# A change to a kernel

A Trainium2 kernel in raw Bass. Each change is traced through the code before it is run; then its result is given, and at the end why.

## The inputs

From the reference program:

~~~python
D_MODEL = 1024
BATCH = 1
SEQ = 1024
DEPTH = 1
HEAD_DIM = 64
FOX_HEADS = 8
SWA_HEADS = 8
SWA_KV_HEADS = 2
SWA_GROUP = SWA_HEADS // SWA_KV_HEADS
MIX_WIDTH = (FOX_HEADS + SWA_HEADS) * HEAD_DIM
Q_BLOCK = 128
WINDOW = 128
FOX_Q_W = FOX_HEADS * HEAD_DIM
FOX_K_W = FOX_HEADS * HEAD_DIM
FOX_V_W = FOX_HEADS * HEAD_DIM
FOX_F_W = FOX_HEADS
SWA_Q_W = SWA_HEADS * HEAD_DIM
SWA_K_W = SWA_KV_HEADS * HEAD_DIM
SWA_V_W = SWA_KV_HEADS * HEAD_DIM
IN_WIDTH = FOX_Q_W + FOX_K_W + FOX_V_W + FOX_F_W + SWA_Q_W + SWA_K_W + SWA_V_W
PEER_HEADS = 8
PEER_QUERY_DIM = 256
PEER_HALF = PEER_QUERY_DIM // 2
N_KEYS = 128
N_EXPERTS = N_KEYS * N_KEYS
PEER_TOPK = 16
PEER_CHUNK = 128
N_MOD = 6
RMS_EPS = 1e-6
NEG_INF = -1e30
kernel_name = "hymba_fox_swa_peer_block"
_drawn_inputs = setup_inputs
def setup_inputs(seed: int = 0) -> dict:
    key = jax.random.key(seed)
    ks = jax.random.split(key, 16)
    D = D_MODEL
    nrm = jax.random.normal
    f32 = jnp.float32
    return {
        "x": nrm(ks[0], (BATCH, SEQ, D), f32),
        "c": nrm(ks[1], (BATCH, D), f32),
        "w_ada": nrm(ks[2], (DEPTH, D, N_MOD * D), f32) * (0.5 * D ** -0.5),
        "b_ada": nrm(ks[3], (DEPTH, N_MOD * D), f32) * 0.1,
        "g_pre_mix": 1.0 + 0.05 * nrm(ks[4], (DEPTH, D), f32),
        "g_post_mix": 1.0 + 0.05 * nrm(ks[5], (DEPTH, D), f32),
        "g_pre_ffn": 1.0 + 0.05 * nrm(ks[6], (DEPTH, D), f32),
        "g_post_ffn": 1.0 + 0.05 * nrm(ks[7], (DEPTH, D), f32),
        "w_in": nrm(ks[8], (DEPTH, D, IN_WIDTH), f32) * D ** -0.5,
        "b_fgate": 3.0 + 0.5 * nrm(ks[9], (DEPTH, FOX_HEADS), f32),
        "swa_sinks": 0.5 * nrm(ks[10], (DEPTH, SWA_HEADS), f32),
        "w_out": nrm(ks[11], (DEPTH, MIX_WIDTH, D), f32) * MIX_WIDTH ** -0.5,
        "w_query": nrm(ks[12], (DEPTH, D, PEER_HEADS * PEER_QUERY_DIM), f32) * D ** -0.5,
        "sub_keys": nrm(ks[13], (DEPTH, PEER_HEADS, 2, N_KEYS, PEER_HALF), f32) * PEER_HALF ** -0.5,
        "w_u": nrm(ks[14], (DEPTH, N_EXPERTS, D), f32) * D ** -0.5,
        "w_v": nrm(ks[15], (DEPTH, N_EXPERTS, D), f32) * D ** -0.5,
    }
def setup_inputs(seed=0):
    import zlib
    import numpy as np
    out = dict(_drawn_inputs(seed))
    spreads = {}
    factors = {'g_post_ffn': 4.009}
    for name, (base, spread) in spreads.items():
        noise = np.random.default_rng([zlib.crc32(name.encode()), seed]).standard_normal(out[name].shape)
        drawn = base * np.exp(spread * noise) if base else spread * noise
        out[name] = __import__('jax').numpy.asarray(drawn.astype(out[name].dtype))
    for name, factor in factors.items():
        out[name] = (out[name] * factor).astype(out[name].dtype)
    return out
~~~

## The kernel

This version passes the check below. Parts that the changes do not touch are left out, as marked.

~~~python
from contextlib import ExitStack
import numpy as np
import concourse.bass as bass
from concourse import mybir
F32 = mybir.dt.float32
F16 = mybir.dt.float16
U32 = mybir.dt.uint32
ALU = mybir.AluOpType
ACT = mybir.ActivationFunctionType
AX_X = mybir.AxisListType.X
P = 128
BANK = 512
D = 1024
T = 1024
KD = D // P
TT = T // P
N_MOD = 6
HD = 64
FOX_H, SWA_H, SWA_KV = 8, 8, 2
# ... lines 20 to 27 left out
V_W = (FOX_H + SWA_KV) * HD
PH = 8
NG = 2 * PH
NK = 128
# ... lines 32 to 34 left out
NBLK = N_EXP // P
GT = 2
TD = T - GT * P
GQ = GT * SLOTS
# ... lines 39 to 44 left out
SCALE = HD ** -0.5
S_H = 16.0
S_U = 64.0
S_A = 64.0
S_V = 64.0
def ctx_tools(nc, ctx):
    def sb(name, shape, dt=F32):
        return ctx.enter_context(nc.sbuf_tensor(name, shape, dt))
    def ps(name, shape, dt=F32):
        return ctx.enter_context(nc.psum_tensor(name, shape, dt))
    def sem(name):
        s = ctx.enter_context(nc.semaphore(name))
        ctx.callback(nc.sync.sem_clear, s)
        return s
    return sb, ps, sem
def turns(eng, count, body):
    body(0)
    with eng.Fori(1, count) as i:
        body(i)
def behind(eng, sem, value):
    if not isinstance(value, int) or value > 0:
        eng.wait_ge(sem, value)
class Chain:
    def __init__(self, eng, sem, start=0, waited=None):
        self.eng, self.sem, self.n, self.start, self.waited = eng, sem, 0, start, waited
    def wait(self, ins):
        ins.then_inc(self.sem, 1)
        self.n += 1
        self.eng.wait_ge(self.sem, self.start + self.n)
    def wait_alone(self, ins):
        self.wait(ins)
        self.eng.sem_inc(self.waited, 1)
# ... lines 77 to 83 stand in the diff
        c_silu = sb("c_silu", [P, KD])
# ... lines 85 to 172 stand in the diff
            dve.wait_ge(root_made, 1)
            ch.wait(nc.vector.reciprocal(inv[:, :], root[:, :]))
            dve.wait_ge(var_made, 1)
            ch.wait(nc.vector.tensor_tensor(tmp[:, :], inv[:, :], inv[:, :], ALU.mult))
# ... lines 177 to 209 stand in the diff
        sb, ps, sem = ctx_tools(nc, ctx)
        RING = 2
        w = sb("w_ring", [P, RING, KD, P])
        w_hi, w_lo = sb("w_hi", [P, RING, KD, P], F16), sb("w_lo", [P, RING, KD, P], F16)
        VF_W = V_W + FOX_H
        wv = sb("wv", [P, KD, VF_W])
        wv_hi, wv_lo = sb("wv_hi", [P, KD, VF_W], F16), sb("wv_lo", [P, KD, VF_W], F16)
        wide = sb("qk_rows", [P, 2, T])
        vals = sb("v_rows", [P, 2, V_W])
# ... lines 219 to 222 left out
        acc = [ps(f"in_ps{i}", [P, 2, BANK]) for i in range(2)]
        acc_v = [ps(f"in_psv{i}", [P, 2, BANK]) for i in range(2)]
        w_in = [sem(f"i_w{i}") for i in range(RING)]
        wv_in, small_in, f_steps = sem("i_wv"), sem("i_small"), sem("i_f")
        hi_made, lo_made, vhi_made, vlo_made = sem("i_hi"), sem("i_lo"), sem("i_vhi"), sem("i_vlo")
        made, taken, v_made, v_taken = sem("i_made"), sem("i_taken"), sem("i_vmade"), sem("i_vtaken")
        stored = [sem(f"i_st{i}") for i in range(2)]
        v_stored = [sem(f"i_vst{i}") for i in range(2)]
        f_act, f_stored = sem("i_fact"), sem("i_fst")
        block = ctx.enter_context(nc.Block())
        w_view = dram["w_in"][0].rearrange("(k p) n -> p k n", p=P)
        tiles = [(j * P, SCALE if j < 4 else 1.0, scratch["qk_fox"][2 * j:2 * j + 2, 0:HD, :]) for j in range(8)]
        tiles += [(COL_SQ + j * P, SCALE if j < 4 else 1.0, scratch["qk_swa"][2 * j:2 * j + 2]) for j in range(5)]
# ... lines 236 to 255 stand in the diff
                for k in range(KD):
                    for wt, h, first, last in ((wv_hi, h_hi, k == 0, False), (wv_hi, h_lo, False, False),
                                               (wv_lo, h_hi, False, k == KD - 1)):
                        mm = nc.tensor.matmul(acc_v[0][0:FOX_H, half, :], wt[:, k, V_W:], h[:, k, cols],
                                              start=first, stop=last)
            mm.then_inc(v_made, 1)
            for t in range(TT):
                pe.wait_ge(v_taken, max(t, 1))
                for lo, hi, half in ((0, BANK, 0), (BANK, V_W, 1)):
                    for k in range(KD):
                        for h, wt, first, last in ((h_hi, wv_hi, k == 0, False), (h_hi, wv_lo, False, False),
                                                   (h_lo, wv_hi, False, k == KD - 1)):
# ... lines 268 to 288 stand in the diff
                    act.wait_ge(made, j - RING + 1)
# ... lines 290 to 295 stand in the diff
            nc.scalar.activation(f_exp[:, :], f_abs[:, :], ACT.Exp, scale=-1.0).then_inc(f_act, 1)
            act.wait_ge(f_act, 2)
            nc.scalar.activation(f_abs[:, :], f_exp[:, :], ACT.Ln, bias=1.0).then_inc(f_act, 1)
            for j in range(NTL):
                act.wait_ge(made, j + 1)
                if j >= 2:
                    act.wait_ge(stored[j % 2], 32 * (j // 2))
                nc.scalar.activation(wide[:, j % 2, :], acc[j % 2][:, :, :].rearrange("p a b -> p (a b)"), ACT.Copy,
                                     scale=tiles[j][1] * DESCALE).then_inc(taken, 1)
                if j + 2 < NTL:
# ... lines 306 to 320 stand in the diff
                                    DESCALE, bias_f[:, 0:1], ALU.mult, ALU.add).then_inc(f_steps, 1)
            dve.wait_ge(f_steps, 1)
            nc.vector.tensor_scalar(f_min[:, :], f_logit[:, :], 0.0, None, ALU.min).then_inc(v_taken, 1)
            nc.vector.memset(f_one[:, :], 1.0).then_inc(f_steps, 1)
            dve.wait_ge(f_act, 3)
            dve.wait_ge(v_taken, 1)
            nc.vector.tensor_tensor(f_min[:, :], f_min[:, :], f_abs[:, :], ALU.subtract).then_inc(f_steps, 1)
            dve.wait_ge(f_steps, 3)
            nc.vector.tensor_tensor_scan(f_sum[:, :], f_one[:, :], f_min[:, :], 0.0, ALU.mult, ALU.add) \
# ... lines 330 to 339 left out
            for j in range(2, NTL):
                split(j)
        @block.gpsimd
        def _(pool):
            pool.wait_ge(f_steps, 5)
            rows = scratch["qk_fox"]
            pool.dma_start(rows[0:FOX_H, HD, :], f_sum[:, :]).then_inc(f_stored, 16)
            pool.dma_start(rows[0:FOX_H, HD + 1, :], f_one[:, :]).then_inc(f_stored, 16)
            pool.dma_start(rows[FOX_H:, HD, :], f_one[:, :]).then_inc(f_stored, 16)
            pool.dma_start(rows[FOX_H:, HD + 1, :], f_neg[:, :]).then_inc(f_stored, 16)
# ... lines 350 to 352 left out
            for j in range(NTL):
                pool.wait_ge(taken, j + 1)
                for head in range(2):
                    pool.dma_start(tiles[j][2][head], wide[head * HD:(head + 1) * HD, j % 2, :]) \
                        .then_inc(stored[j % 2], 16)
def fox_attention(nc, scratch, kept):
    ident, causal = kept["ident"], kept["causal"]
    with ExitStack() as ctx:
        sb, ps, sem = ctx_tools(nc, ctx)
# ... lines 362 to 364 left out
        n_max, row_sum, inv = (sb(f"fx_{n}", [P, 2 * TT]) for n in ("max", "sum", "inv"))
        out = sb("fx_out", [P, 2, TT, HD])
        score = [ps(f"fx_s{i}", [P, 2 * BANK]) for i in range(2)]
        turned = ps("fx_t", [P, 2 * BANK])
# ... lines 369 to 371 left out
        turn_made, turn_kept, mix_made, inv_made, mix_kept = (
            sem(f"fx_{n}") for n in ("turned", "tkept", "mixm", "invm", "mixk"))
        stored = [sem(f"fx_st{i}") for i in range(2)]
        block = ctx.enter_context(nc.Block())
# ... lines 376 to 380 left out
        def _(sp):
            def turn(it):
                for h in range(2):
                    behind(sp, mix_made, it * NU + TT * h)
                    head = it * 2 + h
                    sp.dma_start(q[:, h, :], scratch["qk_fox"][bass.ds(head, 1), :, :].rearrange("h r t -> (h r) t")) \
                        .then_inc(head_in[h], 16)
                    sp.dma_start(k[:, h, :], scratch["qk_fox"][bass.ds(head + FOX_H, 1), :, :]
                                 .rearrange("h r t -> (h r) t")).then_inc(head_in[h], 16)
                    sp.dma_start(v[:, h, :, :], scratch["v"][:, bass.ds(head * HD, HD)]
                                 .rearrange("(b p) d -> p b d", p=P)).then_inc(head_in[h], 16)
            turns(sp, NI, turn)
        @block.tensor
        def _(pe):
            pe.sem_inc(mix_made, TT)
            def turn(it):
                def scores(u):
# ... lines 398 to 401 left out
                    for c in range(0, (i + 1) * P, BANK):
                        w = min(BANK, (i + 1) * P - c)
                        mm = nc.tensor.matmul(score[u % 2][:, c:c + w], q[:, h, i * P:(i + 1) * P],
                                              k[:, h, c:c + w], start=True, stop=True)
                    mm.then_inc(scored, 1)
                def mix(u):
# ... lines 408 to 410 left out
                    for b in range(i + 1):
                        tr = nc.tensor.transpose(turned[:, b * P:(b + 1) * P], prob[:, u % 2, b * P:(b + 1) * P],
                                                 ident[:, :])
                    tr.then_inc(turn_made, 1)
                def weigh(u):
# ... lines 416 to 418 left out
                    for b in range(i + 1):
                        mm = nc.tensor.matmul(mixed[u % 2][:, :], prob_t[:, u % 2, b * P:(b + 1) * P], v[:, h, b, :],
# ... lines 421 to 433 left out
        def _(dve):
            dve.sem_inc(turn_kept, 1)
            dve.sem_inc(mix_kept, 2)
            def turn(it):
# ... lines 438 to 445 left out
                def keep(u):
                    h, i = units[u]
                    dve.wait_ge(turn_made, it * NU + u + 1)
                    dve.wait_ge(mix_made, it * NU + u - 1 + TT)
                    nc.vector.tensor_copy(prob_t[:, u % 2, 0:(i + 1) * P], turned[:, 0:(i + 1) * P]) \
                        .then_inc(turn_kept, 1)
                    nc.vector.reciprocal(inv[:, u:u + 1], row_sum[:, u:u + 1]).then_inc(inv_made, 1)
# ... lines 453 to 471 left out
        def _(act):
            act.sem_inc(probed, 2)
            def turn(it):
                for u, (h, i) in enumerate(units):
                    act.wait_ge(maxed, it * NU + u + 1)
                    if u >= 2:
                        behind(act, inv_made, it * NU + u - 1)
                    else:
                        behind(act, inv_made, it * NU)
                    nc.scalar.activation(prob[:, u % 2, 0:(i + 1) * P], score[u % 2][:, 0:(i + 1) * P], ACT.Exp,
                                         bias=n_max[:, u:u + 1], accum_out=row_sum[:, u:u + 1]).then_inc(probed, 1)
            turns(act, NI, turn)
        @block.gpsimd
        def _(pool):
            def turn(it):
                for h in range(2):
                    pool.wait_ge(mix_kept, it * NU + TT * (h + 1) + 2)
                    pool.dma_start(scratch["mix"][:, bass.ds((it * 2 + h) * HD, HD)].rearrange("(b p) d -> p b d", p=P),
                                   out[:, h, :, :]).then_inc(stored[h], 16)
            turns(pool, NI, turn)
            for h in range(2):
                pool.wait_ge(stored[h], 16 * NI)
def swa_attention(nc, dram, scratch, kept):
    ident = kept["ident"]
    G = SWA_GROUP
    with ExitStack() as ctx:
        sb, ps, sem = ctx_tools(nc, ctx)
# ... lines 499 to 505 left out
        top, n_max, less, sink_exp, row_sum, total, inv = (
            sb(f"sw_{n}", [P, NU, G]) for n in ("top", "max", "less", "sexp", "sum", "tot", "inv"))
        score = [ps(f"sw_s{i}", [P, G, 2 * P]) for i in range(2)]
        turned = ps("sw_t", [P, G, 2 * P])
        mixed = [ps(f"sw_o{i}", [P, G, HD]) for i in range(2)]
        load, scored, biased, tops, maxed, lessed, probed = (
            sem(f"sw_{n}") for n in ("load", "scored", "biased", "tops", "maxed", "lessed", "probed"))
        turn_made, turn_kept, mix_made, totaled, inv_made, mix_kept, stored = (
            sem(f"sw_{n}") for n in ("turned", "tkept", "mixm", "tot", "invm", "mixk", "stored"))
        block = ctx.enter_context(nc.Block())
# ... lines 516 to 521 left out
        def _(sp):
            sp.dma_start(q[:, :, :], scratch["qk_swa"][0:SWA_H].rearrange("h r t -> r h t")).then_inc(load, 16)
            sp.dma_start(k[:, :, :], scratch["qk_swa"][SWA_H:].rearrange("h r t -> r h t")).then_inc(load, 16)
            sp.dma_start(v[:, :, :], scratch["v"][:, FOX_H * HD:].rearrange("(b p) d -> p b d", p=P)).then_inc(load, 16)
            sp.dma_start(bias[:, :, :], dram["swa_bias"]).then_inc(load, 16)
            sp.dma_start(sink[:, :], dram["swa_sinks"][0:1, :].broadcast_to([P, SWA_H])).then_inc(load, 16)
            sp.wait_ge(mix_kept, NU)
            sp.dma_start(scratch["mix"][:, FOX_H * HD:].rearrange("(b p) d -> p b d", p=P),
                         out[:, :, :, :].rearrange("p b h d -> p b (h d)")).then_inc(stored, 16)
            sp.wait_ge(stored, 16)
# ... lines 532 to 542 left out
            def turn(u):
                g, i = units[u]
                pe.wait_ge(probed, (G + 1) * (u + 1))
                if u >= 1:
                    pe.wait_ge(turn_kept, u)
                for n in range(G):
                    for place, b in spans(i):
                        tr = nc.tensor.transpose(turned[:, n, place * P:(place + 1) * P],
                                                 prob[:, u % 2, n, place * P:(place + 1) * P], ident[:, :])
                tr.then_inc(turn_made, 1)
# ... lines 553 to 611 left out
            def keep(u):
                g, i = units[u]
                act.wait_ge(turn_made, u + 1)
                if u >= 2:
                    act.wait_ge(mix_made, u - 1)
                nc.scalar.copy(prob_t[:, u % 2, :, band(i)], turned[:, :, band(i)]).then_inc(turn_kept, 1)
# ... lines 618 to 629 left out
def project_out(nc, dram, scratch, kept, rows, gate2, h_hi, h_lo, h_rows):
    ident, x = kept["ident"], kept["x"]
    gate_row, scale_row, shift_row, gate2_row = rows
    STEPS = TT + 3
    with ExitStack() as ctx:
        sb, ps, sem = ctx_tools(nc, ctx)
        w = sb("wo", [P, 2, D])
        w_hi, w_lo = sb("wo_hi", [P, KD, D], F16), sb("wo_lo", [P, KD, D], F16)
        m = sb("wo_m", [P, 2, D])
        m_hi, m_lo = sb("wo_mhi", [P, 2, D], F16), sb("wo_mlo", [P, 2, D], F16)
        y_row, h, squares = sb("wo_y", [P, 2, D]), sb("wo_h", [P, 2, D]), sb("wo_sq", [P, D])
        sums, var, root, inv, tmp = (sb(f"wo_{n}", [P, STEPS, 2]) for n in ("sum", "var", "root", "inv", "tmp"))
        eps = sb("wo_eps", [P, 2])
        turned, h_turned = ps("wo_t", [P, 2 * BANK]), ps("wo_ht", [P, 2 * BANK])
        acc = [ps(f"wo_y{i}", [P, 2 * BANK]) for i in range(2)]
        w_in, m_in = [sem(f"wo_w{i}") for i in range(2)], [sem(f"wo_m{i}") for i in range(2)]
        whi_made, wlo_made, turn_made, mhi_made, mlo_made, y_made = (
            sem(f"wo_{n}") for n in ("whi", "wlo", "tm", "mhi", "mlo", "ym"))
        consts, y_squared, x_squared, var_made, root_made, step, y_normed, x_made, stored = (
            sem(f"wo_{n}") for n in ("consts", "sqy", "sqx", "var", "root", "step", "yn", "xm", "st"))
        h_made, h_turn, hhi_made, hlo_made = (sem(f"wo_{n}") for n in ("hm", "ht", "hhi", "hlo"))
        block = ctx.enter_context(nc.Block())
# ... lines 652 to 671 left out
            def turn(t):
                pe.wait_ge(m_in[t % 2], 16 * (t // 2 + 1))
                if t >= 1:
                    pe.wait_ge(mlo_made, t)
                for k in range(KD):
                    tr = nc.tensor.transpose(turned[:, k * P:(k + 1) * P], m[:, t % 2, k * P:(k + 1) * P], ident[:, :])
                tr.then_inc(turn_made, 1)
# ... lines 679 to 801 left out
        def _(pool):
            for t in range(TT):
                pool.wait_ge(y_normed, t + 1)
                nc.gpsimd.tensor_tensor(x[:, t, :], x[:, t, :], y_row[:, t % 2, :], ALU.add).then_inc(x_made, 1)
def peer_queries(nc, dram, scratch, h_hi, h_lo):
    with ExitStack() as ctx:
        sb, ps, sem = ctx_tools(nc, ctx)
        w = sb("wq_raw", [P, 2, KD, P])
        w_hi, w_lo = sb("wq_hi", [P, 2, KD, P], F16), sb("wq_lo", [P, 2, KD, P], F16)
        rows = sb("pq_rows", [P, 2, T])
        acc = [ps(f"pq_ps{i}", [P, 2 * BANK]) for i in range(2)]
        w_in = [sem(f"pq_w{i}") for i in range(2)]
        hi_made, lo_made, made, taken = sem("pq_hi"), sem("pq_lo"), sem("pq_made"), sem("pq_taken")
        stored = [sem(f"pq_st{i}") for i in range(2)]
        block = ctx.enter_context(nc.Block())
        w_view = dram["w_query"][0].rearrange("(k p) n -> p k n", p=P)
        NP = NG // 2
        @block.sync
        def _(sp):
            def turn(it):
                for s in range(2):
                    behind(sp, lo_made, it * 2 + s - 1)
                    sp.dma_start(w[:, s], w_view[:, :, bass.ds((it * 2 + s) * P, P)]).then_inc(w_in[s], 16)
            turns(sp, NP, turn)
        @block.scalar
        def _(act):
            def turn(it):
                for s in range(2):
                    act.wait_ge(w_in[s], 16 * it + 16)
                    behind(act, made, it * 2 + s - 1)
                    nc.scalar.activation(w_hi[:, s], w[:, s], ACT.Copy, scale=S_U).then_inc(hi_made, 1)
                    if s == 0 and isinstance(it, int):
                        continue
                    g = it * 2 + s - 1
                    act.wait_ge(made, g + 1)
                    behind(act, stored[1 - s], it * 16 - 16 if s == 0 else it * 16)
                    nc.scalar.activation(rows[:, 1 - s, :], acc[1 - s][:, :], ACT.Copy, scale=1.0 / (S_H * S_U)) \
                        .then_inc(taken, 1)
            turns(act, NP, turn)
            act.wait_ge(made, NG)
            act.wait_ge(stored[1], 16 * (NP - 1))
            nc.scalar.activation(rows[:, 1, :], acc[1][:, :], ACT.Copy, scale=1.0 / (S_H * S_U)).then_inc(taken, 1)
        @block.vector
        def _(dve):
            with dve.Fori(0, NP) as it:
                for s in range(2):
                    dve.wait_ge(hi_made, it * 2 + s + 1)
                    nc.vector.scalar_tensor_tensor(w_lo[:, s], w[:, s], S_U, w_hi[:, s],
                                                   ALU.mult, ALU.subtract).then_inc(lo_made, 1)
        @block.tensor
        def _(pe):
            def turn(it):
                for s in range(2):
                    pe.wait_ge(lo_made, it * 2 + s + 1)
                    behind(pe, taken, it * 2 + s - 1)
                    for c in range(KD):
                        for wt, h, first, last in ((w_hi, h_hi, c == 0, False), (w_hi, h_lo, False, False),
                                                   (w_lo, h_hi, False, c == KD - 1)):
                            for half in range(2):
                                cols = slice(half * BANK, (half + 1) * BANK)
                                mm = nc.tensor.matmul(acc[s][:, cols], wt[:, s, c, :], h[:, c, cols],
                                                      start=first, stop=last)
                    mm.then_inc(made, 1)
            turns(pe, NP, turn)
        @block.gpsimd
        def _(pool):
            with pool.Fori(0, NP) as it:
                for s in range(2):
                    pool.wait_ge(taken, it * 2 + s + 1)
                    pool.dma_start(scratch["pq"][:, bass.ds(it * 2 + s, 1), :].rearrange("p g t -> p (g t)"),
                                   rows[:, s, :]).then_inc(stored[s], 16)
            for s in range(2):
                pool.wait_ge(stored[s], 16 * NP)
def peer_scores(nc, dram, scratch, kept, h_hi, h_lo, h_rows, coef, expert):
    ident, iota = kept["ident"], kept["iota"]
# ... lines 877 to 885 left out
    SUB = 4
    SUBS = GATE_TOK // SUB
    assert SUBS == 4
    with ExitStack() as ctx:
        sb, ps, sem = ctx_tools(nc, ctx)
# ... lines 891 to 897 left out
        sc = [arena[:, 3 + i, :].rearrange("p (g k) -> p g k", g=NG) for i in range(2)]
# ... lines 899 to 901 left out
        gates = [arena[:, 4 * i:4 * i + 4, :].rearrange("p a b -> p (a b)").rearrange("p (k t) -> p k t", k=NK)
                 for i in range(2)]
# ... lines 904 to 909 left out
        second, first = sb("pg_second", [P, 2 * SUB, NK]), sb("pg_first", [P, 2 * SUB, NK])
# ... lines 911 to 917 left out
        turned = ps("x_turned", [P, 4 * P])
# ... lines 919 to 923 left out
        load, keys_turned, keys_kept = sem("pk_ld"), sem("pk_kt"), sem("pk_kk")
# ... lines 925 to 928 left out
        hot, made, taken = sem("pg_hot"), sem("pg_made"), sem("pg_taken")
# ... lines 930 to 933 left out
        block = ctx.enter_context(nc.Block())
        CHAIN = 17
# ... lines 936 to 1344 left out
def peer_outputs(nc, dram, scratch, coef, expert, gate_row, result):
    NB = 4
    TURN = 2 * NB
    N_TURN = NBLK // TURN
# ... lines 1349 to 1351 left out
    with ExitStack() as ctx:
        sb, ps, sem = ctx_tools(nc, ctx)
        x, y = sb("x_again", [P, TT, D]), sb("y_ffn", [P, TT, D])
        squares = sb("fn_sq", [P, D])
        sums, var, root, inv, tmp = (sb(f"fn_{n}", [P, TT]) for n in ("sum", "var", "root", "inv", "tmp"))
# ... lines 1357 to 1366 left out
        gated, ahi_made, alo_made, vhi_made, vlo_made, mixed, added = (
            sem(f"xo_{n}") for n in ("gated", "ahi", "alo", "vhi", "vlo", "mixed", "added"))
        idx_copied, g_added, freed = sem("gv_idxc"), sem("gv_added"), sem("gv_freed")
        g_in = [sem(f"gv_in{i}") for i in range(GRING)]
        x_in, squared, var_made, root_made, step, x_made, stored = (
            sem(f"fn_{n}") for n in ("xin", "sq", "var", "root", "step", "xm", "st"))
        batches = [slice(0, GT)] + [slice(t, t + 1) for t in range(GT, TT)]
        block = ctx.enter_context(nc.Block())
        @block.sync
        def _(sp):
            def turn(it):
# ... lines 1378 to 1396 left out
        def _(pool):
            def turn(it):
# ... lines 1399 to 1418 left out
        def _(act):
            def turn(it):
                for k in range(TURN):
                    n, s, b, par = it * TURN + k, k % 2, k % NB, k // NB
                    if b == 0:
                        behind(act, mixed, it * (2 * BANKS) + (par - 1) * BANKS)
                    act.wait_ge(v_in[s], it * (16 * NB) + 16 * (k // 2 + 1))
                    nc.scalar.activation(v_hi[:, par, b, :], v_raw[:, s, :], ACT.Copy, scale=S_V).then_inc(vhi_made, 1)
                    act.wait_ge(gated, n + 1)
                    nc.scalar.activation(a_hi[:, par, b, :], act_g[:, k % 4, :], ACT.Copy, scale=S_A).then_inc(ahi_made, 1)
# ... lines 1429 to 1441 left out
        def _(pe):
            def turn(it):
                for par in range(2):
# ... lines 1445 to 1447 left out
                    for t in range(TT - GT):
# ... lines 1449 to 1451 left out
                        rows = slice(t * P, (t + 1) * P)
                        for b in range(NB):
                            for a, v, first, last in ((a_hi, v_hi, b == 0, False), (a_hi, v_lo, False, False),
                                                      (a_lo, v_hi, False, b == NB - 1)):
                                for half in range(2):
                                    mm = nc.tensor.matmul(out[2 * (tile % 4) + half][:, :], a[:, par, b, rows],
# ... lines 1458 to 1463 left out
        def _(dve):
            def add(g, par, j):
                t, half = j // 2, j % 2
# ... lines 1467 to 1469 left out
                nc.vector.tensor_tensor(y[:, GT + t, cols], out[2 * ((par * (TT - GT) + t) % 4) + half][:, :],
                                        y[:, GT + t, cols], ALU.add).then_inc(added, 1)
            def turn(it, tile=0):
                for k in range(TURN):
                    n, s, b, par = it * TURN + k, k % 2, k % NB, k // NB
                    dve.wait_ge(vhi_made, n + 1)
                    nc.vector.scalar_tensor_tensor(v_lo[:, par, b, :], v_raw[:, s, :], S_V, v_hi[:, par, b, :],
                                                   ALU.mult, ALU.subtract).then_inc(vlo_made, 1)
                    dve.wait_ge(ahi_made, n + 1)
                    nc.vector.scalar_tensor_tensor(a_lo[:, par, b, :], act_g[:, k % 4, :], S_A, a_hi[:, par, b, :],
                                                   ALU.mult, ALU.subtract).then_inc(alo_made, 1)
                    for i in range(DOTS):
# ... lines 1482 to 1485 left out
                        nc.vector.scalar_tensor_tensor(y[:, tile, :], g_row[:, j % GRING, :], coef[:, bass.ds(q_, 1)],
                                                       y[:, tile, :], ALU.mult, ALU.add).then_inc(g_added, 1)
                    if not (par == 0 and isinstance(it, int) and it == 0):
                        for j in range(b * BANKS // NB, (b + 1) * BANKS // NB):
                            add(it * 2 + (par - 1), 1 - par, j)
# ... lines 1491 to 1493 left out
            turn(0)
            with dve.Fori(1, N_TURN // GT) as it:
                turn(it, 0)
            for tile in range(1, GT):
                with dve.Fori(tile * N_TURN // GT, (tile + 1) * N_TURN // GT) as it:
                    turn(it, tile)
            ch = Chain(dve, step)
            def mean(b):
                tiles = batches[b]
                dve.wait_ge(squared, tiles.stop)
                nc.vector.tensor_scalar(var[:, tiles], sums[:, tiles], 1.0 / D, EPS * (S_A * S_V) ** 2,
                                        ALU.mult, ALU.add).then_inc(var_made, 1)
            def finish(b):
                tiles = batches[b]
                dve.wait_ge(root_made, b + 1)
                dve.wait_ge(var_made, b + 1)
                ch.wait(nc.vector.reciprocal(inv[:, tiles], root[:, tiles]))
                ch.wait(nc.vector.tensor_tensor(tmp[:, tiles], inv[:, tiles], inv[:, tiles], ALU.mult))
                ch.wait(nc.vector.tensor_tensor(tmp[:, tiles], tmp[:, tiles], var[:, tiles], ALU.mult))
                ch.wait(nc.vector.tensor_scalar(tmp[:, tiles], tmp[:, tiles], -0.5, 1.5, ALU.mult, ALU.add))
                ch.wait(nc.vector.tensor_tensor(inv[:, tiles], inv[:, tiles], tmp[:, tiles], ALU.mult))
                for t in range(tiles.start, tiles.stop):
                    ch.wait(nc.vector.scalar_tensor_tensor(y[:, t, :], y[:, t, :], inv[:, t:t + 1], gate_row[:, :],
                                                           ALU.mult, ALU.mult))
                    dve.wait_ge(x_in, 16)
                    nc.vector.tensor_tensor(x[:, t, :], x[:, t, :], y[:, t, :], ALU.add).then_inc(x_made, 1)
            for b in range(len(batches)):
                mean(b)
                if b + 1 < len(batches):
                    for half in range(2):
                        add(2 * N_TURN - 1, 1, 2 * b + half)
                finish(b)
def build(nc, dram, out):
    scratch = {
        "qk_fox": nc.dram_tensor("qk_fox", [2 * FOX_H, AUG, T], F32, kind="Internal").ap(),
        "qk_swa": nc.dram_tensor("qk_swa", [SWA_H + SWA_KV, HD, T], F32, kind="Internal").ap(),
        "v": nc.dram_tensor("v_all", [T, V_W], F32, kind="Internal").ap(),
        "mix": nc.dram_tensor("mix", [T, D], F32, kind="Internal").ap(),
        "x_mid": nc.dram_tensor("x_mid", [T, D], F32, kind="Internal").ap(),
        "pq": nc.dram_tensor("pq", [P, NG, T], F32, kind="Internal").ap(),
# ... lines 1534 to 1540 stand in the diff
        gate2 = sb("gate2", [P, D])
        coef, expert = sb("g_coef", [P, GQ]), sb("g_expert", [P, GQ], U32)
        turned_h = ctx.enter_context(ExitStack())
        hsb, _, _ = ctx_tools(nc, turned_h)
        h_hi, h_lo = hsb("h_hi", [P, KD, T], F16), hsb("h_lo", [P, KD, T], F16)
        h_rows = hsb("h_rows", [P, GT, D])
        kept = {"ident": ident, "iota": iota}
# ... lines 1548 to 1567 stand in the diff
            project_out(nc, dram, scratch, kept, (row[2], row[4], row[3], row[5]), gate2, h_hi, h_lo, h_rows)
            peer_queries(nc, dram, scratch, h_hi, h_lo)
        peer_scores(nc, dram, scratch, kept, h_hi, h_lo, h_rows, coef, expert)
        turned_h.close()
        peer_outputs(nc, dram, scratch, coef, expert, gate2, out[0])
def constants():
    r = np.arange(P)
    dist = r[:, None] + P - np.arange(2 * P)[None, :]
    slopes = 2.0 ** (-8.0 * np.arange(1, SWA_H + 1) / SWA_H)
    bias = np.where(((dist >= 0) & (dist < P))[:, None, :], -slopes[None, :, None] * dist[:, None, :], NEG)
    return {
        "ident": np.eye(P, dtype=np.float32),
        "iota": np.ascontiguousarray(np.broadcast_to(r.astype(np.float32), (P, P))),
        "causal": np.where(r[None, :] <= r[:, None], 0.0, NEG).astype(np.float32),
        "swa_bias": bias.astype(np.float32),
    }
_INS = ["x", "c", "w_ada", "b_ada", "g_pre_mix", "g_post_mix", "g_pre_ffn", "g_post_ffn", "w_in", "b_fgate",
        "swa_sinks", "w_out", "w_query", "sub_keys", "w_u", "w_v"]
def declare(nc, arrays):
    dram = {name: nc.dram_tensor(f"in_{name}", list(a.shape), F32, kind="ExternalInput").ap()
            for name, a in arrays.items()}
    build(nc, dram, nc.dram_tensor("out", [1, T, D], F32, kind="ExternalOutput").ap())
# ... lines 1590 to 1598 left out
~~~

## The check

Each version is built for the chip and then run in the instruction-level simulator with its race detector on. The run must end, and the outputs must be finite and agree with the reference within bounds. A version can fail by a data race, a semaphore race, a deadlock, NaN or inf, wrong values, a read of memory that it has not written, or a refusal by the build. The simulator fills memory that was never written with NaN and refuses most reads of bytes that still belong to an earlier tile. The race detector takes semaphore waits and drains, with what follows from them, as order. Queue order serves between TensorE's matmuls and transposes, except in the row-tile case below; on another engine it does not order a compute instruction's write after an earlier compute instruction's read, whatever the distance. It also counts as data races, when nothing orders them, two engines on one PSUM bank and 32-partition quadrant, reads included; two matmuls from different row tiles of one tiling mode into one bank and quadrant; and two Pool instructions in which different Q7 cores both read or both write the same 16 partitions, the cores being counted from each operand's start partition. A wait on an engine's compute instruction covers its earlier compute instructions. Most reads of SBUF or PSUM bytes last written under another tensor's name are refused, padding included.

## Change 1, to the kernel above

~~~diff
--- before.py
+++ after.py
@@ -77,7 +77,9 @@
 def modulation(nc, dram, kept):
     SLICE = BANK
     NS = N_MOD * D // SLICE
-    RING = 2
+    RING = 3
+    N_TURN = NS // RING
+    x, mod = kept["x"], kept["mod"]
     with ExitStack() as ctx:
         sb, ps, sem = ctx_tools(nc, ctx)
         c_raw = sb("c_raw", [P, KD])
@@ -85,88 +87,78 @@
         c_wide = sb("c_wide", [P, KD, P])
         w = sb("w_ada_ring", [P, RING, KD, SLICE])
         gains = sb("gains", [P, 4, D])
-        mod = kept["mod"]
+        squares = sb("m_squares", [P, D])
+        sums, var, root, tmp = (sb(f"m_{n}", [P, TT]) for n in ("sum", "var", "root", "tmp"))
+        inv = kept["x_inv"]
         out = [ps(f"mod_ps{i}", [P, BANK]) for i in range(RING)]
-        small_in, silu_done, wide_done = sem("m_small_in"), sem("m_silu"), sem("m_wide")
+        c_in, gains_in, const_in = (sem(f"m_{n}") for n in ("cin", "gin", "kin"))
+        silu_done, wide_done = sem("m_silu"), sem("m_wide")
         w_in = [sem(f"m_w_in{i}") for i in range(RING)]
-        slice_made, slice_kept, rows = sem("m_slice_made"), sem("m_slice_kept"), sem("m_rows")
+        slice_made, slice_kept, rows, gate_rows = (sem(f"m_{n}") for n in ("made", "kept", "rows", "gates"))
+        squared, var_made, root_made, steps = (sem(f"m_{n}") for n in ("sq", "var", "root", "step"))
         block = ctx.enter_context(nc.Block())
         w_view = dram["w_ada"][0].rearrange("(p k) n -> p k n", k=KD)
+        X_TURN = TT // N_TURN
+        loads = [3 if n < X_TURN else 2 for n in range(RING)]
         @block.sync
         def _(sp):
-            sp.dma_start(c_raw[:, :], dram["c"].rearrange("b (p k) -> (b p) k", k=KD)).then_inc(small_in, 16)
-            sp.dma_start(mod[:, :], dram["b_ada"][0:1, :].broadcast_to([P, N_MOD * D])).then_inc(small_in, 16)
+            sp.dma_start(c_raw[:, :], dram["c"].rearrange("b (p k) -> (b p) k", k=KD)).then_inc(c_in, 16)
+            def turn(it):
+                for n in range(RING):
+                    behind(sp, slice_made, (it - 1) * RING + n + 1)
+                    col = bass.ds((it * RING + n) * SLICE, SLICE)
+                    sp.dma_start(w[:, n], w_view[:, :, col]).then_inc(w_in[n], 16)
+                    sp.dma_start(mod[:, col], dram["b_ada"][0:1, col].broadcast_to([P, SLICE])).then_inc(w_in[n], 16)
+                    if n < X_TURN:
+                        sp.dma_start(x[:, bass.ds(it * X_TURN + n, 1), :].rearrange("p a d -> p (a d)"),
+                                     dram["x"][0][bass.ds((it * X_TURN + n) * P, P), :]).then_inc(w_in[n], 16)
+            turns(sp, N_TURN, turn)
             for i, name in enumerate(("g_pre_mix", "g_post_mix", "g_pre_ffn", "g_post_ffn")):
-                sp.dma_start(gains[:, i, :], dram[name][0:1, :].broadcast_to([P, D])).then_inc(small_in, 16)
-            for n in range(RING):
-                sp.dma_start(w[:, n], w_view[:, :, n * SLICE:(n + 1) * SLICE]).then_inc(w_in[n], 16)
-            with sp.Fori(0, NS // RING - 1) as it:
-                for n in range(RING):
-                    sp.wait_ge(slice_made, it * RING + n + 1)
-                    sp.dma_start(w[:, n], w_view[:, :, bass.ds((it * RING + RING + n) * SLICE, SLICE)]) \
-                        .then_inc(w_in[n], 16)
+                sp.dma_start(gains[:, i, :], dram[name][0:1, :].broadcast_to([P, D])).then_inc(gains_in, 16)
+            for name in ("ident", "iota", "causal"):
+                sp.dma_start(kept[name][:, :], dram[name]).then_inc(const_in, 16)
+            sp.wait_ge(const_in, 48)
         @block.scalar
         def _(act):
-            act.wait_ge(small_in, 96)
+            act.wait_ge(c_in, 16)
             nc.scalar.activation(c_silu[:, :], c_raw[:, :], ACT.Silu).then_inc(silu_done, 1)
+            for it in range(N_TURN):
+                for n in range(X_TURN):
+                    t = it * X_TURN + n
+                    act.wait_ge(slice_made, it * RING + n + 1)
+                    behind(act, squared, t)
+                    nc.scalar.activation(squares[:, :], x[:, t, :], ACT.Square,
+                                         accum_out=sums[:, t:t + 1]).then_inc(squared, 1)
+            act.wait_ge(var_made, 1)
+            nc.scalar.activation(root[:, :], var[:, :], ACT.Sqrt).then_inc(root_made, 1)
         @block.tensor
         def _(pe):
             pe.wait_ge(wide_done, 1)
-            with pe.Fori(0, NS // RING) as it:
+            def turn(it):
                 for n in range(RING):
-                    pe.wait_ge(w_in[n], 16 * it + 16)
-                    pe.wait_ge(slice_kept, it * RING + n + 1)
+                    pe.wait_ge(w_in[n], it * (16 * loads[n]) + 16 * loads[n])
+                    behind(pe, slice_kept, (it - 1) * RING + n + 1)
                     for k in range(KD):
                         mm = nc.tensor.matmul(out[n][:, :], c_wide[:, k, :], w[:, n, k, :],
                                               start=(k == 0), stop=(k == KD - 1))
                     mm.then_inc(slice_made, 1)
+            turns(pe, N_TURN, turn)
         @block.vector
         def _(dve):
             dve.wait_ge(silu_done, 1)
             nc.vector.tensor_copy(c_wide[:, :, :], c_silu[:, :, None].broadcast_to([P, KD, P])) \
                 .then_inc(wide_done, 1)
-            dve.sem_inc(slice_kept, RING)
-            dve.wait_ge(small_in, 96)
-            with dve.Fori(0, NS // RING) as it:
+            with dve.Fori(0, N_TURN) as it:
                 for n in range(RING):
                     dve.wait_ge(slice_made, it * RING + n + 1)
                     col = bass.ds((it * RING + n) * SLICE, SLICE)
                     nc.vector.tensor_tensor(mod[:, col], out[n][:, :], mod[:, col], ALU.add) \
                         .then_inc(slice_kept, 1)
-            dve.wait_ge(slice_kept, RING + NS)
-            for i, (m, g) in enumerate(((1, 0), (4, 2))):
+            dve.wait_ge(slice_kept, NS)
+            dve.wait_ge(gains_in, 64)
+            for m, g in ((1, 0), (4, 2)):
                 row = mod[:, m * D:(m + 1) * D]
                 nc.vector.scalar_tensor_tensor(row, row, 1.0, gains[:, g, :], ALU.add, ALU.mult).then_inc(rows, 1)
-            for i, (m, g) in enumerate(((2, 1), (5, 3))):
-                row = mod[:, m * D:(m + 1) * D]
-                nc.vector.tensor_tensor(row, row, gains[:, g, :], ALU.mult).then_inc(rows, 1)
-            dve.wait_ge(rows, 4)
-def norm_and_turn(nc, kept, tag, scale_row, shift_row, h_hi, h_lo, h_rows):
-    x, ident = kept["x"], kept["ident"]
-    with ExitStack() as ctx:
-        sb, ps, sem = ctx_tools(nc, ctx)
-        squares = sb(f"{tag}_sq", [P, D])
-        sums, var, root, inv, tmp = (sb(f"{tag}_{n}", [P, TT]) for n in ("sum", "var", "root", "inv", "tmp"))
-        h = sb(f"{tag}_h", [P, 2, D])
-        turned = [ps(f"{tag}_ps{i}", [P, 2, BANK]) for i in range(2)]
-        squared, var_made, root_made, steps = (sem(f"{tag}_{n}") for n in ("s_sq", "s_var", "s_root", "s_step"))
-        h_made, h_turned_sem, hi_made, kept_sem = (sem(f"{tag}_{n}") for n in ("s_h", "s_t", "s_hi", "s_k"))
-        block = ctx.enter_context(nc.Block())
-        @block.scalar
-        def _(act):
-            for t in range(TT):
-                if t:
-                    act.wait_ge(squared, t)
-                nc.scalar.activation(squares[:, :], x[:, t, :], ACT.Square,
-                                     accum_out=sums[:, t:t + 1]).then_inc(squared, 1)
-            act.wait_ge(var_made, 1)
-            nc.scalar.activation(root[:, :], var[:, :], ACT.Sqrt).then_inc(root_made, 1)
-            for t in range(TT):
-                act.wait_ge(h_turned_sem, t + 1)
-                src = turned[t % 2][:, :, :].rearrange("p a (k c) -> p (a k) c", c=P)
-                nc.scalar.activation(h_hi[:, :, t * P:(t + 1) * P], src, ACT.Copy, scale=S_H).then_inc(hi_made, 1)
-        @block.vector
-        def _(dve):
             ch = Chain(dve, steps)
             dve.wait_ge(squared, TT)
             nc.vector.tensor_scalar(var[:, :], sums[:, :], 1.0 / D, EPS, ALU.mult, ALU.add).then_inc(var_made, 1)
@@ -177,33 +169,59 @@
             ch.wait(nc.vector.tensor_tensor(tmp[:, :], tmp[:, :], var[:, :], ALU.mult))
             ch.wait(nc.vector.tensor_scalar(tmp[:, :], tmp[:, :], -0.5, 1.5, ALU.mult, ALU.add))
             ch.wait(nc.vector.tensor_tensor(inv[:, :], inv[:, :], tmp[:, :], ALU.mult))
-            def keep(t):
+            dve.wait_ge(rows, 2)
+        @block.gpsimd
+        def _(pool):
+            pool.wait_ge(slice_kept, NS)
+            pool.wait_ge(gains_in, 64)
+            for m, g in ((2, 1), (5, 3)):
+                row = mod[:, m * D:(m + 1) * D]
+                nc.gpsimd.tensor_tensor(row, row, gains[:, g, :], ALU.mult).then_inc(gate_rows, 1)
+            pool.wait_ge(gate_rows, 2)
+def norm_and_turn(nc, kept, scale_row, shift_row, h_hi, h_lo):
+    x, inv, ident = kept["x"], kept["x_inv"], kept["ident"]
+    with ExitStack() as ctx:
+        sb, ps, sem = ctx_tools(nc, ctx)
+        h = sb("n1_h", [P, 3, D])
+        turned = [ps(f"n1_ps{i}", [P, 2, BANK]) for i in range(2)]
+        scaled, h_made, h_turn, hi_made, lo_made = (sem(f"n1_{n}") for n in ("sc", "hm", "ht", "hi", "lo"))
+        block = ctx.enter_context(nc.Block())
+        @block.scalar
+        def _(act):
+            for t in range(TT):
+                act.wait_ge(h_turn, t + 1)
+                src = turned[t % 2][:, :, :].rearrange("p a (k c) -> p (a k) c", c=P)
+                nc.scalar.activation(h_hi[:, :, t * P:(t + 1) * P], src, ACT.Copy, scale=S_H).then_inc(hi_made, 1)
+        @block.vector
+        def _(dve):
+            def low(t):
                 src = turned[t % 2][:, :, :].rearrange("p a (k c) -> p (a k) c", c=P)
                 dve.wait_ge(hi_made, t + 1)
                 nc.vector.scalar_tensor_tensor(h_lo[:, :, t * P:(t + 1) * P], src, S_H,
                                                h_hi[:, :, t * P:(t + 1) * P], ALU.mult, ALU.subtract) \
-                    .then_inc(kept_sem, 1)
+                    .then_inc(lo_made, 1)
             for t in range(TT):
+                behind(dve, h_turn, t - 2)
+                nc.vector.scalar_tensor_tensor(h[:, t % 3, :], x[:, t, :], inv[:, t:t + 1], scale_row,
+                                               ALU.mult, ALU.mult).then_inc(scaled, 1)
                 if t >= 2:
-                    dve.wait_ge(h_turned_sem, t - 1)
-                ch.wait(nc.vector.scalar_tensor_tensor(h[:, t % 2, :], x[:, t, :], inv[:, t:t + 1], scale_row,
-                                                       ALU.mult, ALU.mult))
-                if h_rows is not None and t < GT:
-                    nc.vector.tensor_tensor(h_rows[:, t, :], h[:, t % 2, :], shift_row, ALU.add)
-                nc.vector.tensor_tensor(h[:, t % 2, :], h[:, t % 2, :], shift_row, ALU.add).then_inc(h_made, 1)
-                if t >= 1:
-                    keep(t - 1)
-            keep(TT - 1)
+                    low(t - 2)
+            low(TT - 2)
+            low(TT - 1)
+        @block.gpsimd
+        def _(pool):
+            for t in range(TT):
+                pool.wait_ge(scaled, t + 1)
+                nc.gpsimd.tensor_tensor(h[:, t % 3, :], h[:, t % 3, :], shift_row, ALU.add).then_inc(h_made, 1)
         @block.tensor
         def _(pe):
             for t in range(TT):
                 pe.wait_ge(h_made, t + 1)
-                if t >= 2:
-                    pe.wait_ge(kept_sem, t - 1)
+                behind(pe, lo_made, t - 1)
                 for k in range(KD):
                     tr = nc.tensor.transpose(turned[t % 2][:, k // 4, (k % 4) * P:(k % 4 + 1) * P],
-                                             h[:, t % 2, k * P:(k + 1) * P], ident[:, :])
-                tr.then_inc(h_turned_sem, 1)
+                                             h[:, t % 3, k * P:(k + 1) * P], ident[:, :])
+                tr.then_inc(h_turn, 1)
 def project_in(nc, dram, scratch, kept, h_hi, h_lo):
     DESCALE = 1.0 / (S_H * S_U)
     with ExitStack() as ctx:
@@ -236,20 +254,36 @@
         NTL = len(tiles)
         @block.sync
         def _(sp):
+            def load(j):
+                sp.dma_start(w[:, j % RING], w_view[:, :, tiles[j][0]:tiles[j][0] + P]).then_inc(w_in[j % RING], 16)
+            for j in range(RING):
+                load(j)
             sp.dma_start(bias_f[:, :], dram["b_fgate"].rearrange("a h -> h a")).then_inc(small_in, 16)
             sp.dma_start(wv[:, :, V_W:], w_view[:, :, COL_FF:COL_SQ]).then_inc(wv_in, 16)
             sp.dma_start(wv[:, :, 0:FOX_H * HD], w_view[:, :, COL_FV:COL_FF]).then_inc(wv_in, 16)
             sp.dma_start(wv[:, :, FOX_H * HD:V_W], w_view[:, :, COL_SV:IN_W]).then_inc(wv_in, 16)
-            for j in range(NTL):
-                if j >= RING:
-                    sp.wait_ge(lo_made, j - RING + 1)
-                sp.dma_start(w[:, j % RING], w_view[:, :, tiles[j][0]:tiles[j][0] + P]).then_inc(w_in[j % RING], 16)
+            for j in range(RING, NTL):
+                sp.wait_ge(lo_made, j - RING + 1)
+                load(j)
             for s in range(2):
                 sp.wait_ge(stored[s], 16 * 2 * ((NTL - s + 1) // 2))
                 sp.wait_ge(v_stored[s], 16 * TT // 2)
             sp.wait_ge(f_stored, 16 * 4)
         @block.tensor
         def _(pe):
+            def heads(j):
+                pe.wait_ge(lo_made, j + 1)
+                if j >= 2:
+                    pe.wait_ge(taken, j - 1)
+                for k in range(KD):
+                    for wt, h, first, last in ((w_hi, h_hi, k == 0, False), (w_hi, h_lo, False, False),
+                                               (w_lo, h_hi, False, k == KD - 1)):
+                        for half in range(2):
+                            mm = nc.tensor.matmul(acc[j % 2][:, half, :], wt[:, j % RING, k, :],
+                                                  h[:, k, half * BANK:(half + 1) * BANK], start=first, stop=last)
+                mm.then_inc(made, 1)
+            heads(0)
+            heads(1)
             pe.wait_ge(vlo_made, 1)
             for half in range(2):
                 cols = slice(half * BANK, (half + 1) * BANK)
@@ -268,21 +302,10 @@
                             mm = nc.tensor.matmul(acc_v[t % 2][:, half, 0:hi - lo], h[:, k, t * P:(t + 1) * P],
                                                   wt[:, k, lo:hi], start=first, stop=last)
                 mm.then_inc(v_made, 1)
-            for j in range(NTL):
-                pe.wait_ge(lo_made, j + 1)
-                if j >= 2:
-                    pe.wait_ge(taken, j - 1)
-                for k in range(KD):
-                    for wt, h, first, last in ((w_hi, h_hi, k == 0, False), (w_hi, h_lo, False, False),
-                                               (w_lo, h_hi, False, k == KD - 1)):
-                        for half in range(2):
-                            mm = nc.tensor.matmul(acc[j % 2][:, half, :], wt[:, j % RING, k, :],
-                                                  h[:, k, half * BANK:(half + 1) * BANK], start=first, stop=last)
-                mm.then_inc(made, 1)
+            for j in range(2, NTL):
+                heads(j)
         @block.scalar
         def _(act):
-            act.wait_ge(wv_in, 48)
-            nc.scalar.activation(wv_hi[:, :, :], wv[:, :, :], ACT.Copy, scale=S_U).then_inc(vhi_made, 1)
             def split(j):
                 act.wait_ge(w_in[j % RING], 16 * (j // RING + 1))
                 if j >= RING:
@@ -290,6 +313,8 @@
                 nc.scalar.activation(w_hi[:, j % RING], w[:, j % RING], ACT.Copy, scale=S_U).then_inc(hi_made, 1)
             split(0)
             split(1)
+            act.wait_ge(wv_in, 48)
+            nc.scalar.activation(wv_hi[:, :, :], wv[:, :, :], ACT.Copy, scale=S_U).then_inc(vhi_made, 1)
             act.wait_ge(f_steps, 1)
             nc.scalar.activation(f_abs[:, :], f_logit[:, :], ACT.Abs).then_inc(f_act, 1)
             act.wait_ge(f_act, 1)
@@ -306,15 +331,15 @@
                     split(j + 2)
         @block.vector
         def _(dve):
-            dve.wait_ge(vhi_made, 1)
-            nc.vector.scalar_tensor_tensor(wv_lo[:, :, :], wv[:, :, :], S_U, wv_hi[:, :, :],
-                                           ALU.mult, ALU.subtract).then_inc(vlo_made, 1)
             def split(j):
                 dve.wait_ge(hi_made, j + 1)
                 nc.vector.scalar_tensor_tensor(w_lo[:, j % RING], w[:, j % RING], S_U, w_hi[:, j % RING],
                                                ALU.mult, ALU.subtract).then_inc(lo_made, 1)
             split(0)
             split(1)
+            dve.wait_ge(vhi_made, 1)
+            nc.vector.scalar_tensor_tensor(wv_lo[:, :, :], wv[:, :, :], S_U, wv_hi[:, :, :],
+                                           ALU.mult, ALU.subtract).then_inc(vlo_made, 1)
             dve.wait_ge(small_in, 16)
             dve.wait_ge(v_made, 1)
             nc.vector.tensor_scalar(f_logit[:, :], acc_v[0][0:FOX_H, :, :].rearrange("p a b -> p (a b)"),
@@ -1534,7 +1559,6 @@
         "acts": nc.dram_tensor("acts", [NBLK, P, TD], F32, kind="Internal").ap(),
         "gates": nc.dram_tensor("gates", [NK, N_PIECE, NK * PIECE], F32, kind="Internal").ap(),
     }
-    x_rows = dram["x"][0]
     with ExitStack() as ctx:
         sb, ps, sem = ctx_tools(nc, ctx)
         ident, iota = sb("ident", [P, P]), sb("iota", [P, P])
@@ -1548,20 +1572,10 @@
         with ExitStack() as front:
             fsb, _, _ = ctx_tools(nc, front)
             causal, mod, x = fsb("causal", [P, P]), fsb("mod", [P, N_MOD * D]), fsb("x_sb", [P, TT, D])
-            kept |= {"causal": causal, "mod": mod, "x": x}
-            with ExitStack() as c2:
-                load = ctx_tools(nc, c2)[2]("const_in")
-                block = c2.enter_context(nc.Block())
-                @block.sync
-                def _(sp):
-                    sp.dma_start(ident[:, :], dram["ident"]).then_inc(load, 16)
-                    sp.dma_start(iota[:, :], dram["iota"]).then_inc(load, 16)
-                    sp.dma_start(causal[:, :], dram["causal"]).then_inc(load, 16)
-                    sp.dma_start(x[:, :, :], x_rows.rearrange("(b p) d -> p b d", p=P)).then_inc(load, 16)
-                    sp.wait_ge(load, 64)
+            kept |= {"causal": causal, "mod": mod, "x": x, "x_inv": fsb("x_inv", [P, TT])}
             modulation(nc, dram, kept)
             row = [mod[:, i * D:(i + 1) * D] for i in range(N_MOD)]
-            norm_and_turn(nc, kept, "n1", row[1], row[0], h_hi, h_lo, None)
+            norm_and_turn(nc, kept, row[1], row[0], h_hi, h_lo)
             project_in(nc, dram, scratch, kept, h_hi, h_lo)
             fox_attention(nc, scratch, kept)
             swa_attention(nc, dram, scratch, kept)
~~~

### Trace

1. The hunks, in order.
 - `modulation` head: `RING` 2 to 3, `N_TURN = NS // RING`, `x` and `mod` from `kept`; new `squares`, `sums`, `var`, `root`, `tmp`, `inv = kept["x_inv"]`; `out` becomes three PSUM banks; new semaphores.
 - `modulation` body: weights, `b_ada` slices and `x` tiles are loaded on `w_in[n]` per turn; constants load here; ACT squares `x`; DVE makes rows 1 and 4 and `inv`; GpSimd makes rows 2 and 5.
 - `norm_and_turn`: statistics gone, `h` has three slots, shift add goes to GpSimd, `low` lags by two.
 - `project_in`: the loads, ACT and DVE splits and `heads(0)`, `heads(1)` move before the V work.
 - `build`: the constants block is removed, `x_inv` added, the call shortened.

2. Numbers: `NS = 6*1024//512 = 12`, `N_TURN = 4`, `X_TURN = 8 // 4 = 2`, `loads = [3, 3, 2]`. Slice index runs 0 to 11 and tile index `it*2+n` runs 0 to 7, so every slice and tile is loaded once. `x` rows `t*P..` into `x[:, t, :]` match the removed `(b p) d -> p b d`.

3. Do several DMAs on one `w_in[n]` make a partial count pass? PE waits `it*(16*loads[n]) + 16*loads[n]`: 48 at turn 0, 96, 192 at turn 3; for n=2, 32 to 128. The next turn's DMAs on that semaphore are issued only after `behind(sp, slice_made, (it-1)*RING+n+1)`; turn 1, n=0 waits 1, turn 3, n=2 waits 9. Those increments come from matmuls behind the full wait, so no later DMA fills an earlier count. The Trainium skill's DMA page says only the full multiple of 16 means the data landed, and the full count is what is awaited.

4. Is `w[:, n]` overwritten while read? The same wait names slice `(it-1)*3+n`, its previous user. It closes.

5. PSUM `out[n]`: PE at turn 0 has non-positive values and skips; turn 1, n=0 waits `slice_kept` 1, turn 3, n=2 waits 9. The DVE add of the slot's previous slice has that number. The old `sem_inc(slice_kept, RING)` is gone and the final wait became `NS`, consistent with 12.

6. Does DVE read `mod[:, col]` before `b_ada` lands? DVE waits `slice_made`, the matmul waited the full `w_in[n]`, which includes the `mod` DMA. Order follows by transitivity. The later DMAs go to other columns.

7. ACT squares tile `t = it*2+n` after `slice_made >= it*3+n+1`; t=0 waits 1, t=3 (it=1, n=1) waits 5, t=7 waits 11. Slices 0, 4 and 10 use `w_in[0]`, `w_in[1]`, `w_in[1]`, in the turn that loaded those tiles. `behind(act, squared, t)` orders the overwrite of `squares`. DVE's `squared` 8 covers all `sums`.

8. DVE tail: after `slice_kept` 12 and `gains_in` 64 it rewrites rows 1 and 4. GpSimd waits the same two and rewrites rows 2 and 5 with gains 1 and 3. The columns are disjoint. GpSimd operands are SBUF fp32 and start at partition 0, so each core keeps its own partitions. `rows` 2 and `gate_rows` 2 are awaited at the end. The chain writes `inv` with `var_made` and `root_made` waits still printed, and awaits its final step.

9. Does anything cycle here? SP needs PE, PE needs DVE's adds, DVE's loop needs only PE; ACT hangs behind PE. Gains are issued after turn 3, whose waits reach `slice_made` 9, met by turn 2. No loop.

10. The removed constants block: `ident`, `iota`, `causal` are loaded with `const_in` and awaited at 48 by SP; their readers come in later blocks. `x` is fully awaited via PE. `x_inv` is entered into `kept` before `modulation`. `x_rows` has no other printed use.

11. Space: the ring is 48 KiB, gains 16, `c_wide` 4, `squares` 4; outside, `mod` 24, `x` 32, `h_hi`/`h_lo` 32, `h_rows` 8, `gate2` 4 and a few KiB more. That is about 176 KiB against the roughly 208 usable in the Trainium skill's SBUF page. Later stages grow only by `x_inv`'s 32 bytes.

12. `norm_and_turn`, slots of `h`: DVE at t=3 waits `h_turn` 1, meaning tile 0 is transposed out of slot 0; t=7 waits 5, tile 4, slot 1. That transpose followed GpSimd's in-place add through `h_made`, so both former accessors are covered. GpSimd waits `scaled` t+1 before reading. PE waits `h_made` t+1.

13. PSUM `turned[t%2]`: ACT reads after `h_turn` t+1, DVE's `low(t)` after `hi_made` t+1, so they are serial on the banks. PE at t=2 waits `lo_made` 1, at t=7 waits 6, i.e. `low(5)`, the same buffer's last reader.

14. Can lag two deadlock? At step t DVE has done `low` to t-3. `low(t-2)` needs tile t-2 transposed, which needs `lo_made` t-3, i.e. `low(t-4)`. After t=7, `low(6)` needs `low(4)` and `low(7)` needs `low(5)`; both are done. GpSimd needs only `scaled`. Free. The last two `lo_made` counts have no wait, and the old `kept_sem` ended alike; the readers of `h_lo` sit in a later block.

15. `project_in` weights: load(2) waits `lo_made` 1, and that DVE op followed ACT's through `hi_made`. ACT `split(2)` waits `made` 1, so `w_hi` slot 0 is read out; DVE's `w_lo` follows by `hi_made` 3.

16. Is the new PE order cyclic? heads(0) and heads(1) need `lo_made` 1 and 2, from splits now ahead of the wv work on ACT and DVE. Then `vlo_made` needs `vhi_made`, which needs `wv_in` 48; SP issues those before any `lo_made` wait. `heads(2)` needs `lo_made` 3: ACT reaches `split(2)` after the f steps and `made` 1, and DVE after its V copies. The V copies sit in omitted lines 330 to 339. By the printed lines PE's V loop waits `v_taken` only. `acc` and `acc_v` are separate banks, so early heads cannot collide with f or V work.

17. Operands with dynamic offsets: `mod[:, col]`, `x[:, bass.ds(..., 1), :]` with a rearrange, and a broadcast `b_ada` slice resemble printed forms (`scratch["pq"]`, DVE's own `mod[:, col]`). The broadcast of a register-offset slice is the only new combination, and nothing printed bars it.

18. Weighing: every moved access has a closing wait. The riskiest is `x` and `b_ada` sharing `w_in[n]`, closed by `pe.wait_ge(w_in[n], it * (16 * loads[n]) + 16 * loads[n])` together with the `slice_made` gate on SP. The forecast is that the version should pass.

Verdict before the run: it passes the check (chance of passing: 87 in 100).

### Result

The version passed the check.

## Why change 1 passed

A near version failed with a semaphore race:

~~~text
SemaphoreRace: DVE (I-21163) waits for semaphore $101 m_bin >= 48, which can be met by SP (I-54) (incremented it to 16), SP (I-56) (incremented it to 32), SP (I-58) (incremented it to 48) and also by SP (I-56) (incremented it to 32), SP (I-58) (incremented it to 48), SP (I-82) (incremented it to 64): on hardware the wait may pass after either.
~~~

From that version to this one (the hunks that bear on the fault; one other is left out):

~~~diff
--- before.py
+++ after.py
@@ -100,4 +100,5 @@
         w_view = dram["w_ada"][0].rearrange("(p k) n -> p k n", k=KD)
         X_TURN = TT // N_TURN
+        loads = [3 if n < X_TURN else 2 for n in range(RING)]
         @block.sync
         def _(sp):
@@ -108,8 +109,8 @@
                     col = bass.ds((it * RING + n) * SLICE, SLICE)
                     sp.dma_start(w[:, n], w_view[:, :, col]).then_inc(w_in[n], 16)
-                    sp.dma_start(mod[:, col], dram["b_ada"][0:1, col].broadcast_to([P, SLICE])).then_inc(bias_in, 16)
-                for n in range(X_TURN):
-                    sp.dma_start(x[:, bass.ds(it * X_TURN + n, 1), :].rearrange("p a d -> p (a d)"),
-                                 dram["x"][0][bass.ds((it * X_TURN + n) * P, P), :]).then_inc(x_in, 16)
+                    sp.dma_start(mod[:, col], dram["b_ada"][0:1, col].broadcast_to([P, SLICE])).then_inc(w_in[n], 16)
+                    if n < X_TURN:
+                        sp.dma_start(x[:, bass.ds(it * X_TURN + n, 1), :].rearrange("p a d -> p (a d)"),
+                                     dram["x"][0][bass.ds((it * X_TURN + n) * P, P), :]).then_inc(w_in[n], 16)
             turns(sp, N_TURN, turn)
             for i, name in enumerate(("g_pre_mix", "g_post_mix", "g_pre_ffn", "g_post_ffn")):
@@ -123,6 +124,7 @@
             nc.scalar.activation(c_silu[:, :], c_raw[:, :], ACT.Silu).then_inc(silu_done, 1)
             for it in range(N_TURN):
-                act.wait_ge(x_in, 16 * X_TURN * (it + 1))
-                for t in range(it * X_TURN, (it + 1) * X_TURN):
+                for n in range(X_TURN):
+                    t = it * X_TURN + n
+                    act.wait_ge(slice_made, it * RING + n + 1)
                     behind(act, squared, t)
                     nc.scalar.activation(squares[:, :], x[:, t, :], ACT.Square,
@@ -135,5 +137,5 @@
             def turn(it):
                 for n in range(RING):
-                    pe.wait_ge(w_in[n], 16 * it + 16)
+                    pe.wait_ge(w_in[n], it * (16 * loads[n]) + 16 * loads[n])
                     behind(pe, slice_kept, (it - 1) * RING + n + 1)
                     for k in range(KD):
@@ -148,5 +150,4 @@
                 .then_inc(wide_done, 1)
             with dve.Fori(0, N_TURN) as it:
-                dve.wait_ge(bias_in, it * (16 * RING) + 16 * RING)
                 for n in range(RING):
                     dve.wait_ge(slice_made, it * RING + n + 1)
~~~

The place most easily broken is the `b_ada` load into `mod[:, col]`, which the DVE add reads.

In the near version every such load raised one `bias_in`, and PE waited only for the weights, `pe.wait_ge(w_in[n], 16 * it + 16)`. The turn-1 loads are held back only by `behind(sp, slice_made, (it - 1) * RING + n + 1)`. At n=0 that asks for `slice_made` 1, which slice 0 reaches without any bias having landed. DVE's wait for 48 could therefore be filled by I-54, I-56 and I-58, or by I-56, I-58 and I-82. I-82 is likely the first turn-1 bias load. The message states the fault: two different sets of increments can meet the wait, and on hardware it may pass after either. The Trainium skill's DMA page gives the hardware side: a later DMA's early engine completions can fill the count.

Here each slice's weights, bias and, for n < 2, `x` tile all raise `w_in[n]`. PE waits for all of them with `it * (16 * loads[n]) + 16 * loads[n]`: 48, 48 and 32 at turn 0. The next loads on that semaphore need `slice_made` from the matmul behind that full wait, so no later DMA can fill an earlier count. DVE and ACT inherit the landing through `slice_made`, so `bias_in` and `x_in` need no wait.

The trace in hindsight. The forecast was right. Step 3 decided it: it showed that the next turn's DMAs on `w_in[n]` come "only after" the `slice_made` gate, itself behind the full count. Steps 6 and 7 carried that to the DVE and ACT reads. This is the property the near version lacked.

One claim in step 17 is too strong: it calls the broadcast of a register-offset slice "the only new combination". DMAs that write SBUF at a register offset, into `mod[:, col]` and `x[:, bass.ds(it * X_TURN + n, 1), :]`, have no counterpart in the printed lines either; the build accepted them.

Step 16 left the V copies to omitted lines; the pass settles that no deadlock arises there in the simulator. Step 17 accepted the broadcast of a register-offset `b_ada` slice because nothing printed bars it, which was a guess; the build accepted it. Step 11's total of about 176 KiB was partly estimated, and the build accepted that as well.

To carry over. When loads in a loop share a semaphore, check that the gate on the next trip's loads comes after the wait that counts the earlier ones, or implies that every load this wait counts has landed, not just the one the gating engine consumed.
